# A change to a kernel

A Trainium2 kernel in Tile for eight cores. Each change is traced through the code before it is run; then its result is given, and at the end why.

## The inputs

From the reference program:

~~~python
D_MODEL = 1024
BATCH = 1
SEQ = 512
DEPTH = 2
GRID_W = 64
CTX_LEN = 256
D_MIX = D_MODEL
N_GROUPS_MIX = 4
GROUP_W = D_MIX // N_GROUPS_MIX
D_FF = 4 * D_MODEL
NORM_EPS = 1e-6
GN_EPS = 1e-5
CONV_K = 31
CONV_NORM_GROUPS = 4
RW_HEAD = 64
RW_HEADS = GROUP_W // RW_HEAD
RW_DECAY_LORA = 64
RW_A_LORA = 64
RW_GATE_LORA = 128
RW_LNX_EPS = 64e-5
POOL_WINDOWS = (2, 4, 8, 16)
POOL_CH = GROUP_W // len(POOL_WINDOWS)
MLA_HEADS = 4
MLA_NOPE = 64
MLA_ROPE = 32
MLA_V = 64
MLA_Q_RANK = 256
MLA_KV_RANK = 128
ROPE_BASE = 10000.0
Q_BLOCK = 128
N_CONV_IN = 2 * GROUP_W
N_POOL_IN = GROUP_W
N_Q_IN = MLA_Q_RANK
N_RW_IN = 3 * GROUP_W + RW_GATE_LORA + 2 * RW_DECAY_LORA + 2 * RW_A_LORA
N_KV_IN = MLA_KV_RANK + MLA_ROPE
OFF_POOL = N_CONV_IN
OFF_Q = OFF_POOL + N_POOL_IN
OFF_RW = OFF_Q + N_Q_IN
OFF_KV = OFF_RW + N_RW_IN
P_IN = OFF_KV + N_KV_IN
RW_R = 0
RW_K = GROUP_W
RW_V = 2 * GROUP_W
RW_G = 3 * GROUP_W
RW_W = RW_G + RW_GATE_LORA
RW_A = RW_W + 2 * RW_DECAY_LORA
~~~

The reference program's inputs, by name, type and shape, before any split over the cores:

~~~text
x: bfloat16 [1, 512, 1024]
c: bfloat16 [1, 1024]
ctx: bfloat16 [1, 256, 1024]
c_ctx: bfloat16 [1024]
ada_w: bfloat16 [2, 1024, 6144]
ada_b: bfloat16 [2, 6144]
norm1_g: bfloat16 [2, 1024]
norm2_g: bfloat16 [2, 1024]
w_in: bfloat16 [2, 1024, 2336]
w_out: bfloat16 [2, 1024, 1024]
conv_dw: bfloat16 [2, 31, 256]
conv_db: bfloat16 [2, 256]
conv_gn_g: bfloat16 [2, 256]
conv_gn_b: bfloat16 [2, 256]
conv_pw: bfloat16 [2, 256, 256]
pool_w: bfloat16 [2, 4, 64, 64]
pool_scale: bfloat16 [2, 256]
rw_mu_prev: bfloat16 [2, 1152]
rw_mu_next: bfloat16 [2, 1152]
rw_w0: bfloat16 [2, 2, 256]
rw_w2: bfloat16 [2, 2, 64, 256]
rw_a0: bfloat16 [2, 2, 256]
rw_a2: bfloat16 [2, 2, 64, 256]
rw_g2: bfloat16 [2, 128, 256]
rw_kk: bfloat16 [2, 256]
rw_ka: bfloat16 [2, 256]
rw_rk: bfloat16 [2, 4, 64]
rw_lnx_g: bfloat16 [2, 256]
rw_lnx_b: bfloat16 [2, 256]
mla_qn_g: bfloat16 [2, 256]
mla_wuq: bfloat16 [2, 256, 384]
mla_kvn_g: bfloat16 [2, 128]
mla_wukv: bfloat16 [2, 128, 512]
mlp_w1: bfloat16 [2, 1024, 4096]
mlp_w2: bfloat16 [2, 4096, 1024]
final_g: bfloat16 [1024]
~~~

## The kernel

This version passes the check below. Parts that the changes do not touch are left out, as marked.

~~~python
import contextlib
import numpy as np
import ml_dtypes
import concourse.bass as bass
from concourse import mybir
F = mybir.ActivationFunctionType
A = mybir.AluOpType
AX = mybir.AxisListType
BF = mybir.dt.bfloat16
F32 = mybir.dt.float32
G8 = [list(range(8))]
ALL8 = ("core_a", "core_b", "hbm")
HD = ("core_a", "core_b")
CDEC = 0.5 * float(np.exp(-0.5))
def input_shard_spec():
    return {
        "x": (None, ALL8, None),
        "ctx": (None, ALL8, None),
        "ada_w": (None, None, ALL8),
        "ada_b": (None, ALL8),
        "mlp_w1": (None, None, ALL8),
        "mlp_w2": (None, ALL8, None),
# ... lines 23 to 65 left out
def bc(ap, axis, n):
    a = ap.unsqueeze(axis)
    shp = list(a.shape)
    shp[axis] = n
    return a.broadcast_to(shp)
def kernel(tc, ins, outs):
    nc = tc.nc
    V, S, P, T, DQ = nc.vector, nc.scalar, nc.gpsimd, nc.tensor, nc.sync
# ... lines 74 to 79 left out
    QS = [slice(0, 64), slice(64, 128)]
    MAN = {mybir.EngineType.PE, mybir.EngineType.DVE, mybir.EngineType.Activation, mybir.EngineType.Pool}
    MAN2 = {mybir.EngineType.PE, mybir.EngineType.DVE, mybir.EngineType.Activation}
    SYNC = mybir.DependencyInfo(mybir.DependencyClass.Sync, mybir.DependencyReason.DATA)
    hd64 = (pid // 2) * 64
    d64 = (pid % 2) * 64
    with tc.sbuf_pool(name="sb", bufs=1) as sb, tc.psum_pool(name="pA", bufs=4) as pA, \
            tc.psum_pool(name="pB", bufs=2) as pB, tc.psum_pool(name="pC", bufs=2) as pC:
        def st(name, shape, dt=BF, tag=None):
            return sb.tile(list(shape), dt, name=name, tag=tag or name)
        def pa(dt=F32):
            return pA.tile([128, 512 if dt == F32 else 1024], dt, tag="a", name="psa")
        def pb(dt=F32):
            return pB.tile([128, 512 if dt == F32 else 1024], dt, tag="b", name="psb")
        def pc(dt=F32):
            return pC.tile([128, 512 if dt == F32 else 1024], dt, tag="c", name="psc")
        def mm(out, lhsT, rhs, start=True, stop=True):
            return T.matmul(out, lhsT, rhs, start=start, stop=stop, skip_group_check=True)
        def tr(out, in_, ident):
            return T.transpose(out, in_, ident)
        def act(out, in_, f, **k):
            return S.activation(out, in_, f, **k)
        def tt(out, a, b, op, eng=None):
            return (eng or V).tensor_tensor(out=out, in0=a, in1=b, op=op)
        def ts(out, a, s1, s2, op0, op1=A.bypass, eng=None):
            return (eng or V).tensor_scalar(out, a, s1, s2, op0, op1)
        def stt(out, a, s, b, op0, op1):
            return V.scalar_tensor_tensor(out=out, in0=a, scalar=s, in1=b, op0=op0, op1=op1)
        def exchange(pairs):
            with tc.collective(replica_groups=G8, shared_outs=[o for o, _, _ in pairs], sems=1) as cc:
                (recv,) = cc.sems
                inc = 0
                for o, i, k in pairs:
                    inc += cc.remote_dma_broadcast_einops(o, i, remote_sem=recv, **k)
                cc.wait_inc(recv, inc, acquire=[o for o, _, _ in pairs])
# ... lines 115 to 120 left out
        RA = st("prowA", [32, 2, 128])
# ... lines 122 to 136 left out
        TRI = cb[:, 0:128]
# ... lines 138 to 166 left out
        def load_params():
            R = st("prow", [85, 2, 128])
# ... lines 169 to 197 left out
        def load_in(l, dep=None, part=0):
            if part != 2:
                W = {}
# ... lines 201 to 203 left out
            else:
                W = W0
# ... lines 206 to 213 left out
        def later(dep, out, in_):
            d = DQ.dma_start(out=out, in_=in_)
            if dep is not None:
                tc.add_manual_dep(d.ins, dep.ins.name, SYNC, reason="weights behind the exchange")
# ... lines 218 to 227 left out
        SW = {}
# ... lines 229 to 235 left out
        SEG = ((0, 0, 64), (1, 64, 96))
        def load_poolw():
            for g in range(4):
                o = 64 * (g % 2)
                DQ.dma_start(out=SW["poolw"][o:o + 64, :, g // 2, o:o + 64], in_=ins["pool_w"][:, g].rearrange("l p c -> p l c"))
        def conv_diags(l, eng):
            cvd = st("cvd", [128, 62, 64])
            for j in range(0, 62, 16):
                n = min(16, 62 - j)
                tt(cvd[:, j:j + n, :], bc(I2, 1, n), bc(pars[:, l, j:j + n], 2, 64), A.mult, eng=eng)
            return cvd
        def load_cp(l, W):
            wi = ins["w_in"][l].rearrange("(k p) c -> p k c", p=128)
            W["cp"] = st("w_cp", [128, 8, 768], tag="big2")
            for k in range(0, 8, 4):
                DQ.dma_start(out=W["cp"][:, k:k + 4, :], in_=wi[:, k:k + 4, 0:768])
        def load_mix(l, W, dep):
            W["wukv"] = st("wukv", [128, 512])
            later(dep, W["wukv"][:], ins["mla_wukv"][l])
            W["wuq"] = st("wuq", [128, 2, 384])
            later(dep, W["wuq"][:], ins["mla_wuq"][l].rearrange("(k p) c -> p k c", p=128))
            W["g2"] = st("g2", [128, 256])
            later(dep, W["g2"][:], ins["rw_g2"][l])
            W["pw"] = st("pw", [128, 2, 256])
            later(dep, W["pw"][:], ins["conv_pw"][l].rearrange("(k p) c -> p k c", p=128))
        def load_out(l, W, dep):
            W["out"] = st("w_out", [128, 8, 1024])
            wo = ins["w_out"][l].rearrange("(k p) c -> p k c", p=128)
            for k in range(0, 8, 2):
                later(dep, W["out"][:, k:k + 2, :], wo[:, k:k + 2, :])
        def load_mlp(l, W, dep):
            W["w1"] = st("w1", [128, 8, 512])
            w1 = ins["mlp_w1"][l].rearrange("(k p) c -> p k c", p=128)
            W["w2"] = st("w2", [128, 4, 1024])
            w2 = ins["mlp_w2"][l].rearrange("(k p) c -> p k c", p=128)
            for k in range(2):
                later(dep, W["w1"][:, 4 * k:4 * k + 4, :], w1[:, 4 * k:4 * k + 4, :])
            for k in range(2):
                later(dep, W["w2"][:, 2 * k:2 * k + 2, :], w2[:, 2 * k:2 * k + 2, :])
        mines = {}
        def ada(l):
            if l == 0:
                aw = aw0
# ... lines 279 to 299 left out
        def gap():
            if gaps:
                gaps.pop(0)()
        def rms_rep(n, pool=pa, a=0):
            sq = st("sq", [128, 8, 96])
            act(sq[:, :, 0:n], x[:, :, a:a + n], F.Square)
            p = pool()
            for k in range(8):
                mm(p[0:n, 0:1], sq[:, k, 0:n], ones_c[:], start=(k == 0), stop=(k == 7))
# ... lines 309 to 315 left out
            ts(dg[0:n, 0:n], identf[0:n, 0:n], r[0:n], None, A.mult)
            p2 = pool()
            mm(p2[:, 0:n], ones_f[0:n, :], dg[0:n, 0:n])
            return p2
        def norm_mod(dst, pieces, gmi, m6, jb, n, done, lo=None, split=False):
            engs = {0: V, 1: P}
            xg = st("xg", [128, 8, 96], F32, tag="YB")
            def pre(segs):
                for s, a, b in segs:
                    tt(xg[:, :, a:b], x[:, :, a:b], bc(gmi[:, :, s], 2, b - a), A.mult, eng=engs[s])
            if not split:
                pre([sg for sg in SEG if sg[1] < n])
                R = rms_rep(n)
            for i, pc in enumerate(pieces):
                if split:
                    pre(pc)
                    a0 = pc[0][1]
                    R = rms_rep(pc[0][2] - a0, pa, a0)
                for s, a, b in pc:
                    tt(xg[:, :, a:b], xg[:, :, a:b], bc(R[:, a - a0:b - a0] if split else R[:, a:b], 1, 8), A.mult)
                for s, a, b in pc:
                    last = tt(dst(a, b), xg[:, :, a:b], bc(m6[:, jb, :, s], 2, b - a), A.add, eng=engs[s] if lo is not None and not split else V)
                done(i)
            if lo is not None:
# ... lines 340 to 344 left out
        def resid(po, m0, nm, a0, pc, m6, jg, rt, eng=None):
            for s, a, b in pc:
                t = rt[:, m0:m0 + nm, a:b]
                tt(t, po[:, :, a - a0:b - a0], bc(m6[:, jg, m0:m0 + nm, s], 2, b - a), A.mult)
            for s, a, b in pc:
                xs = x[:, m0:m0 + nm, a:b]
                last = tt(xs, xs, rt[:, m0:m0 + nm, a:b], A.add, eng=eng)
            return last
        def layer(l, W, m6, gm, hooks):
            NT = 96 if l == 0 else 64
            HT = NT // 2
# ... lines 356 to 358 left out
            NB = 3 if l == 0 else 2
            dgs = [st(f"dgs{g}", [128, 3, 64]) for g in range(3)]
            def mk_dgs(g):
                c0 = st(f"c0_{g}", [128, 1], F32)
                tt(c0[:], muc(g, 0), muc(g, 1), A.add)
                ts(c0[:], c0[:], -1.0, 1.0, A.mult, A.add)
                for s, col in ((0, muc(g, 0)), (1, c0[:]), (2, muc(g, 1))):
                    if g == 2:
                        ts(dgs[g][:, s, :], I2, col, hmask, A.mult, A.mult)
                    else:
                        ts(dgs[g][:, s, :], I2, col, None, A.mult)
            hooks["start"](mk_dgs)
            h = st("h", [128, 8, 96])
            hlo = st("hlo", [128, 8, 96], tag="Z1")
            hlast = norm_mod(lambda a, b: h[:, :, a:b], [[sg] for sg in SEG] if l else [SEG], gm[:, 0], m6, 0, 96, lambda i: None, hlo, split=bool(l))
            hooks["normed"](hlast, mk_dgs)
            wr = W["rwg"]
            wrk = wr[:, :, 0:512].rearrange("p k (a h c) -> p k h a c", a=2, h=4)
            wwa = wr[:, :, 896:1152].rearrange("p k (a d c) -> p k d a c", a=2, d=2)
            def fm(ps, j, w):
                for k in range(8):
                    wk = w(k)
                    if len(wk.shape) == 2:
                        mm(ps[:, 96 * j:96 * j + 96], wk, h[:, k, :], start=(k == 0), stop=(k == 7))
                    else:
                        for a in range(2):
                            mm(ps[64 * a:64 * a + 64, 96 * j:96 * j + 96], wk[:, a], h[:, k, :], start=(k == 0), stop=(k == 7))
# ... lines 386 to 424 left out
            def rope(dst, src, nh, n, tmpname, eng=V):
                t1 = st(tmpname + "a", [96, nh, 32], F32)
                t2 = st(tmpname + "b", [96, nh, 32], F32)
                tt(t1[0:n], src, bc(cosT[0:n], 1, nh), A.mult, eng=eng)
                for a in range(2):
                    for j in range(2):
                        o, q_ = 16 * a + 8 * j, 16 * a + 8 * (1 - j)
                        tt(t2[0:n, :, o:o + 8], src[:, :, q_:q_ + 8], bc(sinT[0:n, o:o + 8], 1, nh), A.mult, eng=eng)
                tt(dst, t1[0:n], t2[0:n], A.add, eng=eng)
            def stack(dst, src, lo_at, eng=V):
                hi = [j for j in range(3) if j != lo_at]
                for j in hi:
                    eng.tensor_copy(dst[:, :, j, :], src)
                tt(dst[:, :, lo_at, :], src, dst[:, :, hi[0], :], A.subtract, eng=eng)
            kv = {}
            def kv_thread():
# ... lines 441 to 451 left out
                QN = st("QN", [128, 3, 2, 96])
# ... lines 453 to 473 left out
            def own_thread():
                tcg = st("tcg", [128, 192], F32)
                act(tcg[:], p3_[:, 192:384], F.Tanh, scale=0.5)
                stt(own[:, 0:2, :].rearrange("p a t -> p (a t)"), tcg[:], 1.0, p3_[:, 0:192], A.add, A.mult)
                yield
                p4_ = pc()
                for a in range(2):
                    fm(p4_, a, lambda k: W["cp"][:, k, 512 + 128 * a:640 + 128 * a])
                fm(p4_, 2, lambda k: wr[:, k, 768:896])
                S.copy(own[:, 2:5, :].rearrange("p a t -> p (a t)"), p4_[:, 0:288])
                exchange([(Eall[:, 1:9], own[:], dict(repeat="R p f t -> S p R f t"))])
# ... lines 485 to 506 left out
                def nslot(s, a):
                    return Eall[:, bass.ds(pid + s, 1), :, a:a + 15].rearrange("p o f t -> p (o f) t")
# ... lines 509 to 604 left out
            def att_thread():
# ... lines 606 to 615 left out
                def hilo(dst, ps, direct=False):
                    if direct:
                        S.copy(dst[0], ps)
                        tt(dst[1], ps, dst[0], A.subtract)
                        return
                    f = st("hlf", [128, 2, 96], F32, tag="tcg")
                    S.copy(f[:, :, 0:NT], ps)
                    S.copy(dst[0], f[:, :, 0:NT])
                    tt(dst[1], f[:, :, 0:NT], dst[0], A.subtract, eng=P)
# ... lines 625 to 648 left out
                PT = st("PT", [96, 8, 384], tag="hid")
                def score(dst, n_, hh, t0, t1, r0, r1, k0, k1):
                    a, b = ((qab[:, 0, hh, t0:t1], ckv[:, r0:r1, 0, k0:k1]), (qab[:, 1, hh, t0:t1], ckv[:, r0:r1, 0, k0:k1]),
                            (qab[:, 0, hh, t0:t1], ckv[:, r0:r1, 1, k0:k1]), (qrT[:, hh, t0:t1], krT[:, r0:r1, k0:k1]))[n_]
                    return mm(dst, a, b, start=(n_ == 0), stop=(n_ == 3))
                def softmax(parts, name, pr):
# ... lines 655 to 668 left out
                    return sm[:, 2:3]
                def flip(pr, o, pool):
                    pt = pool(BF)
                    for r in range(8):
                        tr(pt[0:96, 128 * r:128 * r + 128], pr[:, r, :], ident[:])
                    V.tensor_copy(PT[:, :, o:o + 128], pt[0:96, :].rearrange("p (r t) -> p r t", r=8))
# ... lines 675 to 677 left out
                yd["yat"] = yat
                def out_rows(pool, c, n, inv, put):
                    pol = pool()
                    for r in range(8):
                        mm(pol[:, 0:128], ckt[:, r, :], PT[:, r, 128 * c:128 * c + 128], start=(r == 0), stop=(r == 7))
                    S.copy(ol[:, 128 * c:128 * c + 128], pol[:, 0:128])
                    yield
                    po = pool()
                    for i in range(128 // n):
                        mm(po[n * i:n * i + n, 0:64], ol[:, 128 * c + n * i:128 * c + n * i + n], wkv4[:, i if n == 32 else 2 * c + i, 1, :])
                    act(yt[:, c, :], po[:, 0:64], F.Copy, scale=inv)
                    yield
                    put(pool(BF))
                def pair(hp, sp, pool):
                    s1, s2 = sp[0](), sp[1]()
# ... lines 693 to 698 left out
                    pr = sb.tile([128, 8, 96], BF, name="pr", tag="pr", bufs=2)
                    inv = yield from softmax([(s1[:, 0:384], pr[:, 0:4, :]), (s2[:, 0:384], pr[:, 4:8, :])], f"l{hp}", pr)
                    flip(pr, 128 * hp, pool)
                    yield
                    def put(pt):
                        for e in range(2):
                            q = slice(64 * e, 64 * e + 64)
                            tr(pt[q, 0:64], yt[q, hp, :], ident[q, q])
                        S.copy(yat[:, hp, 0:64], pt[:, 0:64])
                    yield from out_rows(pool, hp, 64, inv, put)
                def context(pool):
                    s1 = pool()
                    for n_ in range(4):
                        for hh in range(4):
                            score(s1[32 * hh:32 * hh + 32, 0:256], n_, hh, 64, 96, 0, 8, 64, 96)
                    yield
                    prc = sb.tile([128, 8, 96], BF, name="pr", tag="pr", bufs=2)
                    P.memset(prc[:], 0.0)
                    inv = yield from softmax([(s1[:, 0:256], prc[:, :, 64:96])], "c", prc)
                    flip(prc, 256, pool)
                    yield
                    def put(pt):
                        tr(pt[0:64, 0:128], yt[:, 2, :], ident[:])
                        for e in range(2):
                            S.copy(yat[64 * e:64 * e + 64, :, 64:96], pt[0:64, 0:128].rearrange("p (h e t) -> p h e t", e=2, t=32)[:, :, e, :])
                    yield from out_rows(pool, 2, 32, inv, put)
                threads["h0"] = pair(0, (pb, pb), pb)
                threads["h1"] = pair(1, (pa, pc), pc)
                if l == 0:
                    threads["hc"] = context(pb)
                yield
                pqr = pb()
# ... lines 731 to 746 left out
            def runs(r, g, o, n):
                if o + 128 * n <= 771:
                    return pb3[r, g, o:o + 128 * n].rearrange("q (i u) -> q i u", u=128)[:, :, 0:64]
                return pb3[r, g, o - 64:o - 64 + 128 * n].rearrange("q (i u) -> q i u", u=128)[:, :, 64:128]
            def shift2(g):
                z = [pa(), pa()]
                for i0, n, o in ((0, 2, 0), (2, 4, 257)):
                    for t in range(3):
                        for p in range(2):
                            for r in range(2):
                                mm(z[r][QS[p], 64 * i0:64 * i0 + 64 * n], dgs[g][QS[r], t, :], runs(QS[r], g, o + 64 * p + t, n), start=(t == 0), stop=(t == 2))
                return z
            lo = slice(64, 128)
            DM, DC = 0, 0
# ... lines 761 to 763 left out
            BV = st("BV", [128, 12, 64])
# ... lines 765 to 817 left out
            EC = st("EC", [128, 6, 2], F32)
            ECf = st("ECf", [128, 12], F32)
            ECb = st("ECb", [128, 12], F32)
            YB = st("YB", [64, 2, 12, 64])
            threads = dict(kv=kv_thread(), own=own_thread(), pool=pool_thread(), conv=conv_thread(), att=att_thread(), val=value_thread())
            if hooks["mixed"]:
                threads["ada"] = hooks["mixed"]()
            def fill(nm, n=1):
                if nm not in threads:
                    return
                for _ in range(n):
                    if next(threads[nm], 0) == 0:
                        return
            fill("kv", 2)
            fill("own")
            zw, za = shift2(0)
            fill("kv")
            th = st("th", [128, 384])
            act(th[:], zw[:, 0:384], F.Tanh)
            zal = st("zal", [128, 384])
            V.tensor_copy(zal[:], za[:, 0:384])
            zr, zk = shift2(1)
            zks = st("zks", [128, 384])
            S.copy(zks[:], zk[:, 0:384])
            fill("kv")
            pw_ = pa()
            mm(pw_[:, 0:384], ones_r[:], bc(W["w0"], 1, 6), start=True, stop=False)
            for i in range(6):
                for q in QS:
                    mm(pw_[q, 64 * i:64 * i + 64], th[q, 64 * i:64 * i + 64], W["w2d"][q], start=False, stop=True)
            pal = pa()
            for q in QS:
                mm(pal[q, 0:384], W["a2d"][q], zal[q, :])
            sg = st("sgw", [128, 384])
            act(sg[:], pw_[:, 0:384], F.Tanh, scale=0.5)
            kkr = st("kkr", [128, 384])
            ts(kkr[:], zks[:], hdc(0), None, A.mult)
            sqk = st("sqk", [128, 384])
            tt(sqk[:], kkr[:], kkr[:], A.mult)
            tha = st("tha", [128, 384])
            act(tha[:], pal[:, 0:384], F.Tanh, scale=0.5, bias=a0h[:])
            zrs = st("zrs", [128, 384], tag="Uo")
            S.copy(zrs[:], zr[:, 0:384])
            lw = st("lw", [128, 6, 64])
            ts(lw[:].rearrange("p i k -> p (i k)"), sg[:], -CDEC, -CDEC, A.mult, A.add)
            ssk = pa()
            for i in range(6):
                for q in QS:
                    mm(ssk[q, i:i + 1], sqk[q, 64 * i:64 * i + 64], ones_c[q, :])
            Eis = st("Eis", [128, 6, 128])
            Ein = st("Ein", [128, 6, 64])
            for hh in range(2):
                pl = pa()
                for i in range(3):
                    for q in QS:
                        mm(pl[q, 128 * i:128 * i + 128], lw[q, 3 * hh + i, :], TRI[q, :])
                plv = pl[:, 0:384].rearrange("p (i c) -> p i c", c=128)
                act(Ein[:, 3 * hh:3 * hh + 3, :], plv[:, :, 0:64], F.Exp, scale=-1.0)
                act(Eis[:, 3 * hh:3 * hh + 3, :], plv, F.Exp)
            D2 = st("D2", [128, 6], F32)
            ts(D2[:], ssk[:, 0:6], 1e-24, None, A.max)
            V.reciprocal(D2[:], D2[:])
            dD = st("dD", [128, 6, 64])
            tt(dD[:], bc(I2, 1, 6), bc(D2[:], 2, 64), A.mult)
            fill("kv", 2)
            pD = pa()
            for q in QS:
                mm(pD[q, 0:384], ones64[q, :], dD[q].rearrange("p i t -> p (i t)"))
            av = st("av", [128, 384], tag="sgw")
            ts(av[:], tha[:], 0.5, 0.5, A.mult, A.add)
            uv = st("uv", [128, 384], tag="th")
            ts(uv[:], av[:], hdc(1), hka[:, 0:1], A.mult, A.add)
            kd = st("kd", [128, 384])
            tt(kd[:], zks[:], uv[:], A.mult)
            t1 = st("t1", [128, 384], tag="zal")
            tt(t1[:], kkr[:], av[:], A.mult)
            fill("att", 1)
            kkn = st("kkn", [128, 384])
            tt(kkn[:], kkr[:], pD[:, 0:384], A.mult)
            AR = st("AR", [128, 6, 2, 64])
            BK = st("BK", [128, 6, 2, 64])
            At = AR[:, :, 0, :]
            Rt = AR[:, :, 1, :]
            rkd = st("rkd", [128, 384])
            tt(rkd[:], zrs[:], kd[:], A.mult, eng=P)
            fill("own")
            def warm(ps, n):
                for _ in range(n):
                    mm(ps[:, 0:512], ident[:], wsrc[:, 0:512])
            def mmp(d, lhsT, rhs, i0=0, n=6):
                ps = pa()
                w = rhs(0, QS[0]).shape[-1]
                warm(ps, d)
                for i in range(i0, i0 + n):
                    for q in QS:
                        first = mm(ps[q, w * (i - i0):w * (i - i0) + w], lhsT(i, q), rhs(i, q))
                if d < 0:
                    hooks["gathered"](first)
                return ps[:, 0:w * n].rearrange("p (i t) -> p i t", t=w)
            sel = lambda t: (lambda i, q: t[q, i, :])
            flat2 = lambda t: (lambda i, q: t[q, i].rearrange("p a t -> p (a t)"))
            Q = st("Q0", [128, 6, 64])
            U = st("U0", [128, 6, 64])
            Uo = st("Uo", [128, 6, 64])
            AA = st("AA", [128, 6, 128])
            Z = st("Z0", [128, 6, 128])
            M1 = st("M1", [128, 6, 64])
            pus, pvs = [], []
            for hh in range(2):
                sl = slice(3 * hh, 3 * hh + 3)
                tt(BK[:, sl, 0, :], v3(t1)[:, sl], Ein[:, sl], A.mult)
                tt(At[:, sl], v3(kkn)[:, sl], Eis[:, sl, 64:128], A.mult)
                tt(BK[:, sl, 1, :], v3(kd)[:, sl], Ein[:, sl], A.mult)
                tt(Rt[:, sl], v3(zrs)[:, sl], Eis[:, sl, 0:64], A.mult)
                pvs.append(mmp(hh - 1, lambda i, q: AR[q, i, 0, :], flat2(BK), 3 * hh, 3))
                pus.append(mmp(0, lambda i, q: BK[q, i, 0, :], flat2(AR), 3 * hh, 3))
            zraw = st("zraw", [128, 6, 128], tag="Z1")
            for hh in range(2):
                sl = slice(3 * hh, 3 * hh + 3)
                tt(Q[:, sl, :], pvs[hh][:, :, 0:64], bc(mQA[:, 0:64], 1, 3), A.mult)
                tt(U[:, sl, :], pus[hh][:, :, 0:64], bc(mUR[:, 0:64], 1, 3), A.mult)
                S.copy(AA[:, sl, 64:128], pvs[hh][:, :, 64:128])
                S.copy(zraw[:, sl, :], pus[hh])
            tt(M1[:], Q[:], bc(I2, 1, 6), A.add)
            tt(Uo[:], zraw[:, :, 0:64], bc(mUo, 1, 6), A.mult, eng=P)
            tt(Z[:, :, 0:64], zraw[:, :, 64:128], bc(mINC, 1, 6), A.mult, eng=P)
            tt(AA[:, :, 64:128], AA[:, :, 64:128], bc(mQA[:, 64:128], 1, 6), A.mult, eng=P)
            fill("pool")
            def ev(name, ps, eng, add=None):
                t = st(name, [128, 6, 64], tag=dict(N1="U0", NT1="Q0", N2="U2", NT2="Q2", NT4="U4", M2="tha", M3="kkr").get(name, name))
                if add is not None:
                    tt(t[:], ps, add[:], A.add)
                elif eng is S:
                    S.copy(t[:], ps)
                else:
                    V.tensor_copy(t[:], ps)
                return t
            def zstep(lhsT, Zi, name, neg=False):
                Zn = st(name, [128, 6, 128], tag=dict(Z2="Z0").get(name, name))
                for hh in range(2):
                    sl = slice(3 * hh, 3 * hh + 3)
                    pz = mmp(DM if hh == 0 else 0, sel(lhsT), sel(Zi), 3 * hh, 3)
                    if neg:
                        stt(Zn[:, sl, :], Zi[:, sl, :], -1.0, pz, A.mult, A.subtract)
                    else:
                        tt(Zn[:, sl, :], pz, Zi[:, sl, :], A.add)
                return Zn
            pu, pv = mmp(DM, sel(Q), sel(U)), mmp(0, sel(U), sel(Q))
            U2, Q2 = ev("U2", pu, S), ev("Q2", pv, V)
            fill("val")
            fill("att")
            pT = pc(BF)
            for i in range(6):
                for q in QS:
                    tr(pT[q, 64 * i:64 * i + 64], BK[q, i, 0, :], ident[q, q])
                    tr(pT[q, 384 + 64 * i:448 + 64 * i], AR[q, i, 0, :], ident[q, q])
            pu, pv = mmp(DM, sel(Q2), sel(U2)), mmp(0, sel(U2), sel(M1))
            U4, M2 = ev("U4", pu, S), ev("M2", pv, V, M1)
            S.copy(Z[:, :, 64:128], pT[:, 0:384].rearrange("p (i t) -> p i t", t=64))
            S.copy(AA[:, :, 0:64], pT[:, 384:768].rearrange("p (i t) -> p i t", t=64))
            fill("val")
            M3 = ev("M3", mmp(DM, sel(U4), sel(M2)), V, M2)
            fill("val")
            fill("att")
            pn, pnt = mmp(DM, sel(M3), sel(Uo)), mmp(0, sel(Uo), sel(M3))
            N, NT_ = ev("N1", pn, S), ev("NT1", pnt, V)
            Z1 = st("Z1", [128, 6, 128])
            for hh in range(2):
                pz = mmp(0, sel(M3), sel(Z), 3 * hh, 3)
                (S.copy if hh else V.tensor_copy)(Z1[:, 3 * hh:3 * hh + 3, :], pz)
            fill("val")
            fill("att")
            pn, pnt = mmp(DM, sel(NT_), sel(N)), mmp(0, sel(N), sel(NT_))
            N2, NT2 = ev("N2", pn, S), ev("NT2", pnt, S)
            Z2 = zstep(NT_, Z1, "Z2")
            fill("val")
            fill("att")
            NT4 = ev("NT4", mmp(DM, sel(N2), sel(NT2)), S)
            fill("val")
            Z3 = zstep(NT2, Z2, "Z1")
            fill("val")
            Z = zstep(NT4, Z3, "Z2", neg=True)
            fill("val", 2)
            fill("conv")
            Wt = st("Wt", [128, 12, 128])
            Wv = Wt[:].rearrange("q (g i p) t -> q g i p t", p=2, g=2)
            pwg = []
            for g in range(2):
                pws = [pb(), pb()] if g else [pa(), pa()]
                for ii in range(3):
                    for p in range(2):
                        mm(pws[p][:, 128 * ii:128 * ii + 128], ident[:], base[:, 6 * g + 2 * ii + p, :], start=(ii == 0), stop=False)
                pwg.append(pws)
            for g in range(2):
                pws = pwg[g]
                for ii in range(3):
                    for p in range(2):
                        mm(pws[p][:, 128 * ii:128 * ii + 128], AA[QS[p], 3 * g + ii, :], Z[QS[p], 3 * g + ii, :], start=False, stop=True)
                V.tensor_copy(Wv[:, g, :, 0, :], pws[0][:, 0:384].rearrange("q (i t) -> q i t", t=128))
                S.copy(Wv[:, g, :, 1, :], pws[1][:, 0:384].rearrange("q (i t) -> q i t", t=128))
            P.memset(SVf[0:64, 0, :], 0.0)
            P.memset(SVb[0:64, 3, :], 0.0)
            of = list(range(12))
            ob = [3, 2, 1, 0] + list(range(11, 3, -1))
            pys = pa()
            begun = set()
            FILL = """val att|val conv att|h0 ada|h0 conv|h0 conv|h0 h1 pool|h1 conv|h1 h0 conv|h1 h0 pool conv|h0 conv|h0""".split("|")
            def y_part(c, lhsT, rhs):
                b = c // 6
                mm(pys[QS[b], 64 * (c % 6):64 * (c % 6) + 64], lhsT, rhs, start=(b not in begun), stop=True)
                begun.add(b)
            for n in range(12):
                cf_, cb_ = of[n], ob[n]
                if n < 11:
                    pst = pa()
                    pf, pbk = pst[lo, 0:64], pst[lo, 64:128]
                    mm(pf, Wt[:, cf_, 64:128], SVf[:, cf_, :])
                    mm(pbk, Wt[:, cb_, 64:128], SVb[:, cb_, :], start=False)
                    ts(SVf[0:64, of[n + 1], :], pf, ECf[lo, cf_:cf_ + 1], None, A.mult)
                    act(SVb[0:64, ob[n + 1], :], pbk, F.Copy, scale=ECb[lo, cb_:cb_ + 1])
                if n == 11:
                    fill("h0")
                y_part(cf_, SVf[:, cf_, :], Wt[:, cf_, 0:64])
                y_part(cb_, SVb[0:64, cb_, :], Wt[0:64, cb_, 0:64])
                if n < 11:
                    for nm in FILL[n].split():
                        fill(nm)
            S.copy(YB[:, 0, 0:6, :].rearrange("p c t -> p (c t)"), pys[0:64, 0:384])
            V.tensor_copy(YB[:, 0, 6:12, :].rearrange("p c t -> p (c t)"), pys[lo, 0:384])
            def rwkv_out_thread():
                yrp = pa()
                for hh in range(4):
                    for d in range(2):
                        first = mm(yrp[0:NT, 64 * hh:64 * hh + 64], YR[:, 2 * hh + d, 0, 0:NT], I2[0:64, :], start=(d == 0), stop=(d == 1))
                hooks["turned"](first)
                xhr = yield from groupnorm(yrp[0:NT, 0:256], 64e-5, "rg_")
                yield
                pbs = pa()
                for hh in range(4):
                    for d in range(2):
                        mm(pbs[64 * (hh % 2):64 * (hh % 2) + 64, 96 * (hh // 2):96 * (hh // 2) + NT], I2[0:64, :], YR[:, 2 * hh + d, 1, 0:NT], start=(d == 0), stop=(d == 1))
                yield
                pt = pa(BF)
                for a in range(2):
                    tr(pt[:, 96 * a:96 * a + NT], xhr[0:NT, 128 * a:128 * a + 128], ident[0:NT, 0:NT])
                yield
                fill("pool", 40)
                yrw = st("yrw", [128, 2, 96])
                yrt = st("yrt", [128, 2, 96], F32)
                for a in range(2):
                    act(yrt[:, a, 0:NT], pt[:, 96 * a:96 * a + NT], F.Identity, scale=par[:, 73 + a:74 + a], bias=par[:, 75 + a:76 + a])
                    tt(yrt[:, a, 0:NT], yrt[:, a, 0:NT], pbs[:, 96 * a:96 * a + NT], A.add)
                tt(yrw[:, :, 0:NT], yrt[:, :, 0:NT], yd["gate"][:, :, 0:NT], A.mult)
                yd["yrw"] = yrw
            YR = st("YR", [64, 8, 2, 96])
            prs = [(YR[:, :, a, 0:64], YB[:, a, 4:12, :], dict(rearrange="R v S t -> S v R t")) for a in range(2)]
            if l == 0:
                prs += [(YR[:, :, a, 64:96], YB[:, a, 0:4, :].rearrange("v c (u t) -> v (c u) t", t=32),
                         dict(rearrange="R v S t -> S v R t")) for a in range(2)]
            exchange(prs)
            mper = 4
            pos = []
            def out_part(po, m0, parts, first):
                for m in range(m0, m0 + mper):
                    for k, src in parts:
                        mm(po[:, NT * (m - m0):NT * (m - m0) + NT], W["out"][:, k, 128 * m:128 * m + 128], src[:, k % 2, 0:NT],
                           start=(first and m == m0 and k == 0), stop=(k == 3))
            def out_thread():
                for nm in ("pool", "conv"):
                    fill(nm, 40)
                for i in range(8 // mper):
                    pos.append(pb())
                for i in range(8 // mper):
                    out_part(pos[i], mper * i, [(k, yd[("ycv", "", "ypl")[k // 2]]) for k in (0, 1, 4, 5)], True)
                    yield
                for nm in ("h0", "h1", "hc"):
                    if nm in threads:
                        fill(nm, 40)
                for i in range(8 // mper):
                    out_part(pos[i], mper * i, [(k, yd["yat"]) for k in (6, 7)], False)
                yield
            threads["out"] = out_thread()
            ORDER = """h1 h1 conv* hc h1 pool h1 pool conv h1 hc conv h1 h1 hc pool rwo conv h0 h1 rwo h0 hc conv h1 rwo conv hc h0 rwo h1 conv rwo hc
                h1 h0 hc out h1 out rwo hc out"""
            threads["rwo"] = rwkv_out_thread()
            for nm in ORDER.split():
                if nm == "conv*":
                    while not yd.get("cv"):
                        fill("conv")
                elif nm in threads:
                    fill(nm)
            fill("rwo", 9)
            fill("out", 9)
            yrw = yd["yrw"]
            rt = st("rtmp", [128, 8, 96], F32, tag="hid")
            for i, po in enumerate(pos):
                out_part(po, mper * i, ((2, yrw), (3, yrw)), False)
                hooks["res"] = resid(po[:, 0:mper * NT].rearrange("p (m t) -> p m t", t=NT), mper * i, mper, 0, [sg for sg in SEG if sg[1] < NT], m6, 2, rt, V if i else P)
            ms_.__exit__(None, None, None)
            PCS = [[(1, 64, 96)], [(0, 0, 64)]] if l == 0 else [[(0, 0, 32)], [(0, 32, 64)]]
            OFF = [pc[0][1] for pc in PCS]
            HTS = [pc[0][2] - pc[0][1] for pc in PCS]
            h2 = [st(f"h2_{c}", [128, 8, HTS[c]], tag=("kkn", "zks")[c] if HTS[c] < 64 else "Wt") for c in range(2)]
            bases = [0, HTS[0], HTS[0] + HTS[1]]
            blk = [hflat[:, 64 * bases[c]:64 * bases[c + 1]].rearrange("p (r k t) -> p r k t", r=8, k=8) for c in range(2)]
            def h2at(a, b):
                c = OFF.index(a)
                return h2[c][:, :, 0:b - a]
            with tc.collective(replica_groups=G8, shared_outs=blk, sems=2) as cc:
                def send(c):
                    cc.remote_dma_broadcast_einops(blk[c], h2[c][:], remote_sem=cc.sems[c], repeat="R p k t -> S p R k t")
                n2last = norm_mod(h2at, PCS, gm[:, 1], m6, 3, NT, send)
                for c in range(2):
                    cc.wait_inc(cc.sems[c], 16, acquire=[blk[c]])
            hooks["normed2"](n2last)
            hid = st("hid", [128, 4, 8 * NT])
            for c in range(2):
                NC = 8 * HTS[c]
                for m in range(4):
                    ph = pa()
                    for k in range(8):
                        first = mm(ph[:, 0:NC], W["w1"][:, k, 128 * m:128 * m + 128], blk[c][:, :, k, :], start=(k == 0), stop=(k == 7))
                        if c == m == k == 0:
                            hooks["gathered2"](first)
                    rl = sb.tile([128, 512], BF, name="rl", tag="pr", bufs=2)
                    act(rl[:, 0:NC], ph[:, 0:NC], F.Relu)
                    tt(hid[:, m, 8 * bases[c]:8 * bases[c + 1]], rl[:, 0:NC], rl[:, 0:NC], A.mult)
            mo = st("mo", [128, 6144], tag="big2")
            mov = [mo[:, 64 * bases[c]:64 * bases[c + 1]].rearrange("p (r m t) -> p r m t", r=8, m=8) for c in range(2)]
            with tc.collective(replica_groups=G8, shared_outs=blk, sems=2) as cc:
                for c in (1, 0):
                    NC = 8 * HTS[c]
                    for m in range(8):
                        ph = pa()
                        for k in range(4):
                            mm(ph[:, 0:NC], W["w2"][:, k, 128 * m:128 * m + 128], hid[:, k, 8 * bases[c]:8 * bases[c + 1]], start=(k == 0), stop=(k == 3))
                        dst = mov[c][:, :, m, :]
                        src = ph[:, 0:NC].rearrange("p (r t) -> p r t", r=8)
                        if m % 2:
                            S.copy(dst, src)
                        else:
                            V.tensor_copy(dst, src)
                    cc.remote_dma_broadcast_einops(blk[c], mov[c], remote_sem=cc.sems[c], rearrange="R p S m t -> S p R m t")
                for c in (1, 0):
                    cc.wait_inc(cc.sems[c], 16, acquire=[blk[c]])
            rt = st("rtmp", [128, 8, 96], F32, tag="hid")
            for c in (1, 0):
                NC = 8 * HTS[c]
                pr = pb()
                for r in range(8):
                    mm(pr[:, 0:NC], ident[:], blk[c][:, r], start=(r == 0), stop=(r == 7))
                hooks["end"] = resid(pr[:, 0:NC].rearrange("p (m t) -> p m t", m=8), 0, 8, OFF[c], PCS[c], m6, 5, rt)
        def finish_ada(g):
            while True:
                try:
                    next(g)
                except StopIteration as e:
                    return e.value
        ada0 = ada(0)
        next(ada0)
        parA = st("parA", [128, 2, 32], F32)
        p0 = pa(BF)
        for l in range(2):
            tr(p0[:, 32 * l:32 * l + 32], RA[:, l, :], ident[0:32, 0:32])
        V.tensor_copy(identf[:], ident[:])
        V.tensor_copy(parA[:].rearrange("p l c -> p (l c)"), p0[:, 0:64])
        next(ada0)
        x = st("x", [128, 8, 96], F32)
        p0 = pa(BF)
        for k in range(8):
            tr(p0[:, 96 * k:96 * k + 96], xin[:, 128 * k:128 * k + 128], ident[0:96, 0:96])
        xfirst = V.tensor_copy(x[:].rearrange("p k t -> p (k t)"), p0[:, 0:768])
        m60, gm0 = finish_ada(ada0)
        load_in(0, mines[0], 2)
        SW["w2d"] = st("w2d", [128, 2, 64])
        SW["a2d"] = st("a2d", [128, 2, 64])
        for h in range(2):
            DQ.dma_start(out=SW["w2d"][64 * h:64 * h + 64], in_=ins["rw_w2"][:, 0].rearrange("l p c -> p l c"))
            DQ.dma_start(out=SW["a2d"][64 * h:64 * h + 64], in_=ins["rw_a2"][:, 0].rearrange("l p c -> p l c"))
        SW["w0"] = st("w0", [1, 2, 64])
        DQ.dma_start(out=SW["w0"][:], in_=ins["rw_w0"][:, 0].unsqueeze(0))
        for nm in ("w2d", "a2d", "w0", "poolw"):
            W0[nm] = SW[nm][:, 0]
        load_cp(0, W0)
        load_mix(0, W0, None)
        aw1, nx, cvds = {}, {}, {}
        def start0(mk):
            def one():
                V.memset(SW["poolw"][:], 0.0)
                V.tensor_copy(base[0:64, :, 64:128], bc(I2[0:64], 1, 12))
                next(lp)
            def two():
                next(lp)
                mk(0)
            gaps.extend((one, two))
        def normed0(inst, mk):
            mk(1)
            mk(2)
            next(lp)
            ms0.__exit__(None, None, None)
            load_poolw()
            with tc.issue_after(inst.ins):
                hk0["cvd"] = conv_diags(0, V)
        def normed1(inst, mk):
            for g in range(3):
                mk(g)
        def gathered0(inst):
            load_out(0, W0, inst)
            aw1["t"] = st("ada_w", [128, 8, 768], tag="big2")
            src = ins["ada_w"][1].rearrange("(k p) c -> p k c", p=128)
            for m in range(3):
                later(inst, aw1["t"][:, :, 256 * m:256 * m + 256], src[:, :, 256 * m:256 * m + 256])
            load_mlp(0, W0, inst)
        def turned0(inst):
            nx["W"] = load_in(1, inst)
            for nm in ("w2d", "a2d", "w0", "poolw"):
                nx["W"][nm] = SW[nm][:, 1]
        def mixed0():
            nx["ada"] = ada(1)
            next(nx["ada"])
            next(nx["ada"])
            yield
        def gathered2_0(inst):
            load_mix(1, nx["W"], inst)
            load_out(1, nx["W"], inst)
        def normed2_0(inst):
            with tc.issue_after(inst.ins):
                hk1["cvd"] = conv_diags(1, V)
        hk0 = dict(turned=turned0, prev=xfirst, wsrc=pb3[:].rearrange("p a t -> p (a t)"), normed2=normed2_0, normed=normed0, start=start0, gathered=gathered0, mixed=mixed0, gathered2=gathered2_0)
        hk1 = dict(turned=lambda i: None, normed2=lambda i: None, normed=normed1, start=lambda mk: None, gathered=lambda i: load_mlp(1, nx["W"], i), mixed=None, gathered2=lambda i: None)
        layer(0, W0, m60, gm0, hk0)
        load_cp(1, nx["W"])
        hk1["wsrc"] = hk0["wsrc"]
        hk1["prev"] = hk0["end"]
        with tc.issue_after(hk0["res"].ins):
            mod1 = finish_ada(nx["ada"])
        layer(1, nx["W"], *mod1, hk1)
        R = rms_rep(64)
        xo = st("xo", [128, 8, 64], tag="h")
        xr = st("xr", [128, 8, 96], F32, tag="YB")
        tt(xr[:, :, 0:64], x[:, :, 0:64], bc(R[:, 0:64], 1, 8), A.mult)
        for k in range(8):
            ts(xo[:, k, :], xr[:, k, 0:64], pars[:, 0, 77 + k:78 + k], None, A.mult)
        pt = pa(BF)
        for k in range(8):
            tr(pt[0:64, 128 * k:128 * k + 128], xo[:, k, :], ident[:])
        om = st("om", [64, 1024], tag="ckt")
        V.tensor_copy(om[:], pt[0:64, 0:1024])
        oall = st("oall", [64, 8, 1024], tag="w_out")
        exchange([(oall[:], om[:], dict(repeat="R p f -> S p R f"))])
        DQ.dma_start(out=outs[0][0].rearrange("(r p) f -> p r f", p=64), in_=oall[:])
~~~

## The check

Each version is built for the chip and then run in the instruction-level simulator with its race detector on. The run must end, and the outputs must be finite and agree with the reference within bounds. A version can fail by a data race, a semaphore race, a deadlock, NaN or inf, wrong values, a read of memory that it has not written, or a refusal by the build. The simulator fills memory that was never written with NaN and refuses most reads of bytes that still belong to an earlier tile. Tile gives a tile its slot at its first write; tiles of one tag take their slots in the order in which the code first writes them, while other ready work may be reordered; a deadlock over slots is found when the kernel is built.

## Change 1, to the kernel above

~~~diff
--- before.py
+++ after.py
@@ -1021,7 +1021,7 @@
             ob = [3, 2, 1, 0] + list(range(11, 3, -1))
             pys = pa()
             begun = set()
-            FILL = """val att|val conv att|h0 ada|h0 conv|h0 conv|h0 h1 pool|h1 conv|h1 h0 conv|h1 h0 pool conv|h0 conv|h0""".split("|")
+            FILL = """val att conv|val conv att conv|h0 ada conv|h0 h1 conv|h0 h1 conv|h0 h1 conv|h0 h1 conv h0|h1 conv h0 pool|h1 conv h0 pool|h1 conv h0|h1 conv""".split("|")
             def y_part(c, lhsT, rhs):
                 b = c // 6
                 mm(pys[QS[b], 64 * (c % 6):64 * (c % 6) + 64], lhsT, rhs, start=(b not in begun), stop=True)
@@ -1097,8 +1097,7 @@
                     out_part(pos[i], mper * i, [(k, yd["yat"]) for k in (6, 7)], False)
                 yield
             threads["out"] = out_thread()
-            ORDER = """h1 h1 conv* hc h1 pool h1 pool conv h1 hc conv h1 h1 hc pool rwo conv h0 h1 rwo h0 hc conv h1 rwo conv hc h0 rwo h1 conv rwo hc
-                h1 h0 hc out h1 out rwo hc out"""
+            ORDER = """conv* hc conv h1 h0 conv hc pool h1 h0 hc rwo conv pool h0 h1 conv hc rwo conv pool h1 rwo hc conv pool rwo out hc rwo out hc out"""
             threads["rwo"] = rwkv_out_thread()
             for nm in ORDER.split():
                 if nm == "conv*":
~~~

### Trace

1. Hunk one rewrites `FILL`, the eleven groups of thread steps traced between the chunks of the scan. It moves steps of `conv`, `h0`, `h1` and `pool`, so it alters the trace order on PSUM tags a, b, c and on the threads' SBUF tags. Hunk two rewrites `ORDER`, the steps after `exchange(prs)`: `conv`, `hc`, `h0`, `h1`, `pool`, `rwo`, `out`. No shape or semaphore count changes.

2. Does the loop still index legally? `fill` runs for n = 0 to 10. The new string has groups `val att conv`, `val conv att conv`, `h0 ada conv`, then eight more, so eleven. At n=0 `h0` is not needed; at n=2 it is. `att` is stepped three times before the loop (4 counting the one before `kkn`), then at n=0 and n=1, as before. `val` is likewise still stepped twice. `threads["h0"]` is registered in `att_thread` at the same `att` step as before, ahead of n=2. This place closes.

3. `h0` steps: n=2,3,4,5, twice at 6, then 7,8,9 and the explicit one at n=11, ten in all, plus three in `ORDER`: thirteen. The old text gave nine plus four: thirteen. Thus `h0`, which uses tag b, is as far along before the first `out` as before.

4. `h1` steps: n=3 to 10 give eight, and `ORDER` gives four before `out`: twelve, against fifteen before. `h1` is `pair(1, (pa, pc), pc)`, so its late tiles are on tag c, which `pos` does not hold. `out_thread` drains it with `fill(nm, 40)`. A shortfall there touches no tag b slot.

5. `conv` and `pool` bodies are left out, so their slots under the earlier stepping cannot be traced. `out_thread` and `rwo` drain them with `fill("pool", 40)` or `fill(nm, 40)`.

6. `hc` in layer 0 is `context(pb)`; tag b has two slots. Its printed stops: one `yield` after the scores; those inside `yield from softmax(...)`, call them s; one after `flip`; two in `out_rows`. Then a further resume runs `put(pool(BF))`. Completion takes 1 + s + 1 + 2 + 1 = 5 + s steps. The body of `softmax` is partly left out, but `return sm[:, 2:3]` consumed by `yield from` makes it a generator, so it contains a yield; s is at least 1 unless that yield is skipped.

7. Steps of `hc` before the first `out`. Old order: after `conv*`, `h1 hc`, `h1 hc`, `h0 hc`, `conv hc`, `rwo hc`, `h0 hc`: seven, enough for s up to 2. New order: `conv* hc`, `conv hc`, `h0 hc`, `conv hc`, `rwo hc`: five. Even s = 1 needs six.

8. What does the first `out` take? It runs `pos.append(pb())` for i = 0 and 1, then `out_part(pos[i], ...)` writes both with k = 0,1,4,5. Both tag b slots now belong to `pos[0]` and `pos[1]`. They are last read in `resid(po[...])`, after all of `ORDER`.

9. The sixth `hc` step follows. With s = 1 it is `put(pool(BF))`: `tr(pt[0:64, 0:128], yt[:, 2, :], ident[:])` first writes a third tag b tile, which must wait for `pos[0]` to be released. With s = 2 the `po` tile of `out_rows` already meets the same wait.

10. Can `pos[0]` be released without it? Its release follows `out_part(pos[i], ..., yd["yat"])` for k = 6,7 and then `resid`. Those matmuls read `yat[:, :, 64:96]`, which `put` fills through `S.copy(yat[64 * e:..., :, 64:96], pt...)` from the blocked tile. So the slot waits for `resid`, `resid` for the matmul, the matmul for `yat`, and `yat` for the slot. Data dependences and the code order of first writes in tag b close the cycle; reordering of other ready work cannot break it.

11. Is there another source of `pt`? `context(pb)` passes only `pb`, and `pB` has `bufs=2`. Layer 1 has no `hc`, but layer 0 is scheduled first.

12. Weighing: the slot cycle is certain on every schedule given one executed yield in `softmax`. Unseen `conv` steps are only possible trouble. The forecast is a deadlock over tag b, found when the kernel is built; the remaining doubt is the hidden yield count.

Verdict before the run: it deadlocks (chance of passing: 9 in 100).

### Result

The version deadlocked.

~~~text
concourse.bass_interp.DeadlockException: Deadlock detected!
Tile psb_1974 (needed by I-1975, InstMatmult from kernel.py::99) is waiting for a slot of tag 'b' of pool 'pB' (bufs=2); all of that tag's slots are held by psb_1927, psb_1928.
If the tiles on a line above must be live at the same time, raise bufs= for their tag or give some of them another tag.
Core 0, ins I-1976, InstTensorCopy from kernel.py::723 deadlocked waiting for instruction I-1975, InstMatmult from kernel.py::99 to complete in instruction I-1976
Core 0, ins I-1977, InstTensorCopy from kernel.py::723 deadlocked waiting for instruction I-1975, InstMatmult from kernel.py::99 to complete in instruction I-1977
Core 0, ins I-1977, InstTensorCopy from kernel.py::723 deadlocked waiting for instruction I-1976, InstTensorCopy from kernel.py::723 to start in instruction I-1977
Core 0, ins I-1978, InstMatmult from kernel.py::97 deadlocked waiting for instruction I-1977, InstTensorCopy from kernel.py::723 to complete in instruction I-1978
Core 0, ins I-1978, InstMatmult from kernel.py::97 deadlocked waiting for instruction I-1976, InstTensorCopy from kernel.py::723 to complete in instruction I-1978
Core 0, ins I-1978, InstMatmult from kernel.py::97 deadlocked waiting for instruction I-1975, InstMatmult from kernel.py::99 to start in instruction I-1978
Core 0, ins I-1979, InstMatmult from kernel.py::97 deadlocked waiting for instruction I-1978, InstMatmult from kernel.py::97 to start in instruction I-1979
Core 0, ins I-1980, InstMatmult from kernel.py::97 deadlocked waiting for instruction I-1977, In
~~~

## Trying a fix

Steps 7, 9 and 10 found this fault: psb_1974, needed by I-1975 from kernel.py::99, is the `put` transpose tile; psb_1927 and psb_1928 are `pos`. The cut message fits s = 1. A repair has to finish `hc` before the first `out`; reordering only that tail preserves the new interleaving.

~~~diff
--- before.py
+++ after.py
@@ -1098,5 +1098,5 @@
                 yield
             threads["out"] = out_thread()
-            ORDER = """conv* hc conv h1 h0 conv hc pool h1 h0 hc rwo conv pool h0 h1 conv hc rwo conv pool h1 rwo hc conv pool rwo out hc rwo out hc out"""
+            ORDER = """conv* hc conv h1 h0 conv hc pool h1 h0 hc rwo conv pool h0 h1 conv hc rwo conv pool h1 rwo hc conv hc pool rwo hc out rwo out out"""
             threads["rwo"] = rwkv_out_thread()
             for nm in ORDER.split():
~~~

Seven `hc` steps now precede the first `out`, one more than the six needed with s = 1, so `put` takes its tag b slot before `pos` holds both. `h0` keeps its thirteen steps. The risk is a conflict with left-out `conv` or `pool` tiles, or a later fault in layer 1 that this deadlock hid. The matching old counts make a pass likely. Chance of passing: 80 in 100.

The patched version passed the check.

The pass confirms that finishing `hc` before `out` cures the fault for the check; the patched version was not run on a chip. "fits s = 1" is a guess at left-out lines and false: `put` would then run before `pos[1]` is written, so s = 2 and seven steps are needed. "before the first `out`" is stricter than necessary: the second suffices. Overlap of `hc` with `out` is given up; draining `hc` in `out_thread` is another place.

## Why change 1 failed

The deciding rule is that a tile takes its slot at its first write and tag b has two slots (`pB`, `bufs=2`), as the code and the tool show. `pos[0]` takes one in the first `out` step and `pos[1]` the other in the second, because the `yield` stands inside the loop over `out_part`. Both are kept until the `resid` after `ORDER`.

With s = 2, the sixth `hc` step writes `po` between those two `out` steps and still finds a slot. The seventh, after the second `out`, runs `put`, whose transpose finds none. The matmuls on `yd["yat"]` need its copies, so the slots are not released.

Before the change, seven `hc` steps preceded the first `out`. That count alone protected these lines, since `out_thread` drains only `pool` and `conv` before `pb()` is called. The patched version restores it.

On a chip. The build stops while the instructions are being ordered, so no program exists and nothing reaches a chip.

The trace in hindsight. Steps 7 and 10 carried the right forecast: five `hc` steps against seven, and `yat` closing the cycle once `pos` holds both tag b slots. The recount agrees: `h0` 13 and 13, `h1` 12 against 15, `hc` completing on step 5 + s. Step 2 miscounts `att`: it is stepped four times before the loop after the one before `kkn`, five in all, which changes nothing between the versions. Step 8 is false: the first `out` writes only `pos[0]` before its `yield`. Step 9 is therefore false too, since the sixth `hc` step still finds a slot that `pos` does not hold. Step 12 calls the cycle certain given one executed yield, but with s = 1 `hc` would finish on that sixth step and this cycle would not form. The value of s rested on the left-out `softmax`, which step 6 handled as at least 1. The message shows the transpose of `put` blocked, not the earlier `po` tile. That fits s = 2; with s = 3 `po` would have been the blocked tile. The doubt about unseen `conv` steps did not show up: the patched version keeps the rewritten `FILL` and passes.

To carry over. When generator steps are reordered, count for each thread the resumes made before another thread takes all slots of a shared tag and holds them, and place each taking at the tile's first write. Then check whether the holder's release needs an output of a thread that still has a tile of that tag to write.
